# A change to a kernel

A Trainium2 kernel in raw Bass. Each change is traced through the code before it is run; then its result is given, and at the end why.

## The inputs

From the reference program:

~~~python
D_MODEL = 1024
BATCH = 1
SEQ = 256
DEPTH = 1
D_MIX = D_MODEL
HEAD_DIM = 64
MLSTM_HEADS = (D_MIX // 2) // HEAD_DIM
MOBA_HEADS = (D_MIX // 2) // HEAD_DIM
MLSTM_WIDTH = MLSTM_HEADS * HEAD_DIM
MOBA_WIDTH = MOBA_HEADS * HEAD_DIM
MLSTM_CHUNK = 128
CONV_WIDTH = 4
MOBA_BLOCK = 256
MOBA_TOPK = 3
MOBA_Q_CHUNK = 64
N_EXPERTS = 32
TOP_K = 4
D_FF = D_MODEL
SWIGLU_LIMIT = 7.0
SWIGLU_ALPHA = 1.702
PLE_DIM = 256
RMS_EPS = 1e-6
PROJ_COLS = 4 * MLSTM_WIDTH + 2 * MLSTM_HEADS + 3 * MOBA_WIDTH
kernel_name = "hymba_mlstm_moba_moe_block"
_drawn_inputs = setup_inputs
def setup_inputs(seed: int = 0) -> dict:
    key = jax.random.key(seed)
    ks = jax.random.split(key, 24)
    L = DEPTH
    def nrm(k, shape, scale):
        return jax.random.normal(k, shape, jnp.float32) * scale
    return {
        "x": nrm(ks[0], (BATCH, SEQ, D_MODEL), 1.0),
        "p": nrm(ks[1], (DEPTH, BATCH, SEQ, PLE_DIM), 1.0),
        "mix_norm_g": 1.0 + nrm(ks[2], (L, D_MODEL), 0.02),
        "w_in": nrm(ks[3], (L, D_MODEL, PROJ_COLS), D_MODEL ** -0.5),
        "conv_w": nrm(ks[4], (L, CONV_WIDTH, 2 * MLSTM_WIDTH), CONV_WIDTH ** -0.5),
        "conv_b": nrm(ks[5], (L, 2 * MLSTM_WIDTH), 0.02),
        "igate_b": nrm(ks[6], (L, MLSTM_HEADS), 0.1),
        "fgate_b": jnp.linspace(3.0, 6.0, MLSTM_HEADS, dtype=jnp.float32) + nrm(ks[7], (L, MLSTM_HEADS), 0.1),
        "mlstm_head_g": 1.0 + nrm(ks[8], (L, MLSTM_HEADS, HEAD_DIM), 0.02),
        "q_norm_g": 1.0 + nrm(ks[9], (L, HEAD_DIM), 0.02),
        "k_norm_g": 1.0 + nrm(ks[10], (L, HEAD_DIM), 0.02),
        "w_out": nrm(ks[11], (L, D_MIX, D_MODEL), D_MIX ** -0.5),
        "ffn_norm_g": 1.0 + nrm(ks[12], (L, D_MODEL), 0.02),
        "w_router": nrm(ks[13], (L, D_MODEL, N_EXPERTS), D_MODEL ** -0.5),
        "b_router": nrm(ks[14], (L, N_EXPERTS), 0.01),
        "w_gate_up": nrm(ks[15], (L, N_EXPERTS, D_MODEL, 2 * D_FF), D_MODEL ** -0.5),
        "b_gate_up": nrm(ks[16], (L, N_EXPERTS, 2 * D_FF), 0.02),
        "w_down": nrm(ks[17], (L, N_EXPERTS, D_FF, D_MODEL), D_FF ** -0.5),
        "b_down": nrm(ks[18], (L, N_EXPERTS, D_MODEL), 0.02),
        "ple_norm_g": 1.0 + nrm(ks[19], (L, D_MODEL), 0.02),
        "w_ple_gate": nrm(ks[20], (L, D_MODEL, D_MODEL), D_MODEL ** -0.5),
        "w_ple_proj": nrm(ks[21], (L, PLE_DIM, D_MODEL), PLE_DIM ** -0.5),
    }
def setup_inputs(seed=0):
    import zlib
    import numpy as np
    out = dict(_drawn_inputs(seed))
    spreads = {}
    factors = {'igate_b': 64.0,
     'q_norm_g': 4.822,
     'b_gate_up': 5.928,
     'b_down': 6.833,
     'ple_norm_g': 46.166}
    for name, (base, spread) in spreads.items():
        noise = np.random.default_rng([zlib.crc32(name.encode()), seed]).standard_normal(out[name].shape)
        drawn = base * np.exp(spread * noise) if base else spread * noise
        out[name] = __import__('jax').numpy.asarray(drawn.astype(out[name].dtype))
    for name, factor in factors.items():
        out[name] = (out[name] * factor).astype(out[name].dtype)
    return out
~~~

## The kernel

This version passes the check below. Parts that the changes do not touch are left out, as marked.

~~~python
from contextlib import ExitStack
import concourse.bass as bass
from concourse import mybir
F32 = mybir.dt.float32
I32 = mybir.dt.int32
U32 = mybir.dt.uint32
ALU = mybir.AluOpType
ACT = mybir.ActivationFunctionType
AX = mybir.AxisListType
P = 128
EPS = 1e-6
LIMIT = 7.0
# ... lines 13 to 17 left out
def hybrid_layer(nc, x, p, mix_norm_g, w_in, conv_w, conv_b, igate_b, fgate_b, mlstm_head_g, q_norm_g,
                 k_norm_g, w_out, ffn_norm_g, w_router, b_router, w_gate_up, b_gate_up, w_down, b_down,
                 ple_norm_g, w_ple_gate, w_ple_proj, out):
    S, D = x.shape[1:]
# ... lines 22 to 24 left out
    K = D // P
    TT = S // P
    W = H * DH
    CONV = conv_w.shape[1]
    PAIRS = E // 2
    NB = 512
    HALVES = D // NB
    IG = 4 * W
    MB = IG + 2 * H
    SECTIONS = [MB, MB + W, MB + 2 * W, 0, W, 2 * W, 3 * W]
# ... lines 35 to 51 left out
    TRI = P + S
    ROWS = 10
    QUADS = TT * HALVES
    ROUNDS = PAIRS + 1
    assert S == 2 * P and D == 2 * NB and W == NB and 2 * DH == P and PLE == 2 * P and E == 32
# ... lines 57 to 74 left out
    with ctx:
        def sb(name, shape, dt=F32):
            return ctx.enter_context(nc.sbuf_tensor(name, shape, dt))
        def sem(name):
            return ctx.enter_context(nc.semaphore(name))
        hu = ctx.enter_context(nc.psum_tensor("hu", [P, 4, NB], F32))
        po = ctx.enter_context(nc.psum_tensor("po", [P, 2, NB], F32))
        aux = ctx.enter_context(nc.psum_tensor("aux", [P, 2, NB], F32))
        ring = sb("ring", [P, RING, 4096])
        ident = sb("ident", [P, P])
        iota_e = sb("iota_e", [P, E])
# ... lines 86 to 91 stand in the diff
        sel_part = sb("sel_part", [P, E])
        eps_t = sb("eps_t", [P, 1])
        bias = sb("bias", [P, D])
        xt = sb("xt", [P, TT, D])
        big1 = sb("big1", [P, TT * D])
        pt_in = sb("pt_in", [P, TT, PLE])
        num_xg = sb("num_xg", [P, TT * H * (DH + 1) + K * P])
        early = sb("early", [P, 3 * 2 * TRI + 5 * S])
        stat = sb("stat", [P, 64])
        acol = sb("acol", [P, TT, H])
        emc = sb("emc", [P, TT, H])
        negmax = sb("negmax", [P, 2, 2])
        psum_ = sb("psum_", [P, 2, 2])
        lg = sb("lg", [P, TT, E])
        top = sb("top", [P, TT, 8])
        topi = sb("topi", [P, TT, 8], U32)
        topf = sb("topf", [P, TT, 8])
        mask = sb("mask", [P, TT, E])
        gates = sb("gates", [P, TT, E])
        posm = sb("posm", [P, TT, E + 2])
        cnt = sb("cnt", [P, 8])
        npass_i = sb("npass_i", [1, 1], I32)
# ... lines 114 to 122 left out
        tri, before, ones, dist, small = (const(n) for n in (P, P, P, TRI, 256))
        VX = TT * H * (DH + 1)
        hT = ring[:, 6, 0:K * S].rearrange("p (k s) -> p k s", k=K)
        big3 = ring[:, 6, K * S:2 * K * S]
        vx = ring[:, 7, 0:VX].rearrange("p (t h d) -> p t h d", t=TT, h=H)
        vb = ring[:, 7, VX:VX + TT * W].rearrange("p (t n) -> p t n", t=TT)
        og = ring[:, 7, VX + TT * W:VX + 2 * TT * W].rearrange("p (t n) -> p t n", t=TT)
        mixT = ring[:, 8, 0:K * S].rearrange("p (k s) -> p k s", k=K)
        big2 = ring[:, 8, K * S:2 * K * S]
        num = num_xg[:, 0:VX].rearrange("p (t h d) -> p t h d", t=TT, h=H)
        w_if = ring[:, 7, VX:VX + K * 32].rearrange("p (k c) -> p k c", k=K)
        gpart = num_xg[:, 0:S]
# ... lines 135 to 140 stand in the diff
        bqT = big3.rearrange("p (k s) -> p k s", k=K)
        normed = ring[:, 8, 0:K * S].rearrange("p (i n) -> p i n", n=NB)
        xs = big1[:].rearrange("p (t d) -> p t d", t=TT)
        h2 = xs
        hm = xs
        expo, dmat, smat = (early[:, i * 2 * TRI:(i + 1) * 2 * TRI].rearrange("p (a b) -> p a b", a=2) for i in range(3))
# ... lines 147 to 152 stand in the diff
        gatesT = early[64:64 + E, 5 * S:6 * S]
        junk = early[:, 1536:1536 + NB]
        lpart = early[:, 2048:2048 + S]
        eq = early[:, 2304:2304 + S].rearrange("p (t e k) -> p t e k", t=TT, e=E)
        glu = early[:, 1536:1536 + NB]
        lin = early[:, 2048:2048 + NB]
        sig = early[:, 2560:2560 + NB]
        actT = early[:, 3072:3072 + NB].rearrange("p (f s) -> p f s", s=P)
        out_s = num_xg[:, 0:2 * NB].rearrange("p (e n) -> p e n", e=2)
        pT = pt_in[:].rearrange("p t n -> p (t n)").rearrange("p (k s) -> p k s", s=S)
        lin2 = ring[:, X3_SLOT, 0:TT * D].rearrange("p (t d) -> p t d", t=TT)
        y_junk = early[:, 2560:2560 + NB]
        x3T = ring[:, X3_SLOT, TT * D:TT * D + K * S].rearrange("p (k s) -> p k s", k=K)
        const_ready = sem("const_ready")
        zero_ready = sem("zero_ready")
# ... lines 168 to 173 stand in the diff
        ring_full = [sem(f"ring_full{i}") for i in range(RING)]
        chunk_done = sem("chunk_done")
        job_ps = sem("job_ps")
        gpart_ps = sem("gpart_ps")
        gpart_ready = sem("gpart_ready")
        ss_ready = sem("ss_ready")
# ... lines 180 to 189 left out
        lpart_ready = sem("lpart_ready")
        logit_ps = sem("logit_ps")
        route = sem("route")
        mask_ready = sem("mask_ready")
        negtop_ready = sem("negtop_ready")
        gates_ready = sem("gates_ready")
# ... lines 196 to 202 stand in the diff
        gate_ps = sem("gate_ps")
        gate_step = sem("gate_step")
        gate_act = sem("gate_act")
        gcol_ps = sem("gcol_ps")
        acol_ready = sem("acol_ready")
        emc_ready = sem("emc_ready")
# ... lines 209 to 275 left out
        w_in_k = w_in[0].rearrange("(k p) n -> p k n", p=P)
# ... lines 277 to 284 left out
        def slot(n, width, parts):
            return ring[:, PRE_SLOT[n], 0:parts * width].rearrange("p (k n) -> p k n", n=width)
        def wait_chunk(eng, n):
            eng.wait_ge(ring_full[PRE_SLOT[n]], 16 * PRE_SLOT[:n + 1].count(PRE_SLOT[n]))
# ... lines 289 to 321 left out
        QUAD_BANKS = [hu[:, 2, :], hu[:, 3, :], po[:, 0, :], po[:, 1, :]]
        X3_BANKS = [po[:, 1, :], hu[:, 0, :], hu[:, 2, :], hu[:, 3, :]]
        LAST_BANKS = [aux[:, 0, :], aux[:, 1, :], hu[:, 1, :], po[:, 0, :]]
        def quad(buf, q):
            return buf[:, q // HALVES, (q % HALVES) * NB:(q % HALVES + 1) * NB]
        negm_d = nc.dram_tensor("negm_scratch", (H, S), F32).ap()
        block = ctx.enter_context(nc.Block())
        @block.sync
        def _(sp):
            for tt in range(TT):
                sp.dma_start(xt[:, tt, :], x_src[:, tt, :]).then_inc(x_loaded[tt], 16)
            def load(n, dst, src):
# ... lines 334 to 340 stand in the diff
                load(n, slot(n, NB, K), w_in_k[:, :, SECTIONS[n]:SECTIONS[n] + NB])
                if n == 5:
                    sp.dma_start(pt_in[:], p_src).then_inc(late_loaded, 16)
                    sp.dma_start(g_head[:], mlstm_head_g[0].rearrange("h d -> (h d)")
                                 .rearrange("(o n) -> o n", o=1).to_broadcast([P, W])).then_inc(late_loaded, 16)
                    sp.dma_start(g_perm[:], ffn_norm_g[0].rearrange("(q k) -> q k", k=K)).then_inc(late_loaded, 16)
                    sp.dma_start(brb[:], b_router.to_broadcast([P, E])).then_inc(late_loaded, 16)
            load(CHUNK_WO_B, slot(CHUNK_WO_B, D, 4), w_out_k[:, 4:8, :])
            sp.dma_start(w_r[:], w_router[0].rearrange("(k p) e -> p k e", p=P)).then_inc(wr_loaded, 16)
            for j in range(2):
                sp.dma_start(bias[32 * j:32 * j + E, :], b_gate_up[0][:, j * D:(j + 1) * D]).then_inc(late_loaded, 16)
            sp.dma_start(bias[64:64 + E, :], b_down[0]).then_inc(late_loaded, 16)
            sp.wait_ge(negm_stored, 16)
            sp.dma_start(negbc.rearrange("p h s -> p (h s)"), negm_d.rearrange("h s -> (h s)").rearrange("(o n) -> o n", o=1)
                         .to_broadcast([P, H * S])).then_inc(negbc_loaded, 16)
            load(CHUNK_WO_A, slot(CHUNK_WO_A, D, 4), w_out_k[:, 0:4, :])
            def load_position(m):
                dst = ring[:, SLOT_OF[m], :]
                full = ring_full[SLOT_OF[m]]
                if AT[m] is None:
                    sp.dma_start(w_pp, w_pp_k).then_inc(full, 16)
# ... lines 362 to 365 left out
                if m in HALVED:
                    sp.dma_start(dst[:, 0:2 * D], src[:, 0:2 * D]).then_inc(half_loaded, 16)
                else:
                    sp.dma_start(dst, src).then_inc(full, 16)
            def load_second_half(m):
# ... lines 371 to 373 left out
                sp.dma_start(ring[:, SLOT_OF[m], 2 * D:4 * D], src[:, 2 * D:4 * D]).then_inc(ring_full[SLOT_OF[m]], 16)
            def refill(ps, m):
                if m == RING:
                    sp.wait_ge(half_done, ps + 1)
                else:
                    wait_released(sp, ps, occupant(m))
                load_position(m)
                if m == RING:
                    wait_released(sp, ps, occupant(m))
# ... lines 383 to 385 left out
            for m in range(RING):
                if m == 6:
                    sp.wait_ge(hm_ready, 2)
                elif m == 8:
                    sp.wait_ge(lpart_ps, TT)
                elif m == 9:
                    sp.wait_ge(pos_ps, TT)
                else:
                    sp.wait_ge(chunk_done, FREED[m])
# ... lines 395 to 397 left out
            sp.wait_ge(npass_ready, 1)
            npass = sp.value_load(npass_i[0:1, 0:1], min_val=1, max_val=S // SLOTS)
            with sp.If(npass > 1):
                with sp.Fori(1, npass) as ps:
                    for m in range(RING):
                        wait_released(sp, ps - 1, max(i for i in range(POSITIONS) if SLOT_OF[i] == SLOT_OF[m]))
# ... lines 404 to 406 left out
            for c in range(2):
                wait_released(sp, npass - 1, occupant(POSITIONS + c))
                sp.dma_start(final_slot(c, D, 4), w_pg_k[:, 4 * c:4 * c + 4, :]).then_inc(ring_full[SLOT_OF[POSITIONS + c]], 16)
            for q in range(QUADS):
                sp.wait_ge(fin_step, 2 * q + 2)
                sp.dma_start(quad(out_dst, q), quad(xs, q)).then_inc(stored, 16)
            sp.wait_ge(stored, 16 * TT * HALVES)
        @block.gpsimd
        def _(pool):
            g = nc.gpsimd
            g.memset(eps_t[:], EPS).then_inc(const_ready, 1)
            g.memset(rows, 0.0).then_inc(zero_ready, 1)
            g.memset(w_if, 0.0).then_inc(zero_ready, 1)
            g.memset(ident[:], 0.0).then_inc(zero_ready, 1)
            g.memset(sel_part[:], 0.0).then_inc(zero_ready, 1)
            pool.wait_ge(zero_ready, 4)
            g.affine_select(out=ident[:], in_=ident[:], compare_op=ALU.not_equal, fill=1.0, base=0,
                            pattern=[[-1, P]], channel_multiplier=1).then_inc(const_ready, 1)
            pool.wait_ge(const_ready, 2)
            for j in range(4):
                d = sel_part[32 * j:32 * j + 32, :]
                g.affine_select(out=d, in_=d, compare_op=ALU.not_equal, fill=1.0, base=0,
                                pattern=[[-1, E]], channel_multiplier=1).then_inc(const_ready, 1)
            pool.wait_ge(const_ready, 6)
            g.memset(zrow[:], 0.0).then_inc(const_ready, 1)
# ... lines 432 to 438 left out
            g.affine_select(out=dist[:, 0:P], in_=dist[:, 0:P], compare_op=ALU.is_ge, fill=MASKED, base=0,
                            pattern=[[-1, P]], channel_multiplier=1).then_inc(const_ready, 1)
            g.affine_select(out=dist[:, P:TRI], in_=dist[:, P:TRI], compare_op=ALU.is_ge, fill=MASKED, base=P,
                            pattern=[[-1, S]], channel_multiplier=1).then_inc(const_ready, 1)
            g.affine_select(out=tri[:], in_=tri[:], compare_op=ALU.is_ge, fill=0.0, base=0,
                            pattern=[[1, P]], channel_multiplier=-1).then_inc(const_ready, 1)
            g.affine_select(out=before[:], in_=before[:], compare_op=ALU.is_gt, fill=0.0, base=0,
                            pattern=[[1, P]], channel_multiplier=-1).then_inc(const_ready, 1)
            g.memset(ones[:], 1.0).then_inc(const_ready, 1)
            g.memset(vx[:, :, :, DH:DH + 1], 1.0).then_inc(const_ready, 1)
            g.iota(iota_e[:], pattern=[[1, E]], base=0, channel_multiplier=0,
                   allow_small_or_imprecise_dtypes=True).then_inc(const_ready, 1)
            g.iota(iota_s[:], pattern=[[1, SLOTS]], base=1, channel_multiplier=0,
                   allow_small_or_imprecise_dtypes=True).then_inc(const_ready, 1)
            def mask_decay(h):
                pool.wait_ge(dmat_ready, h + 1)
                d = decays[:, h % 4, :].rearrange("p (b s) -> p b s", b=3)[:, 0:3:2, :]
                g.tensor_tensor(d, d, tri[:].rearrange("p (o s) -> p o s", o=1).to_broadcast([P, 2, P]),
                                ALU.mult).then_inc(dmask_ready, 1)
            def head_squares(grp):
                pool.wait_ge(post_step, POST * grp + 4)
                c = grp * S
                g.tensor_tensor(hm[:, :, W + c:W + c + S], hm[:, :, c:c + S], hm[:, :, c:c + S], ALU.mult)\
                 .then_inc(post_sq, 1)
            def output_gain(tt):
                pool.wait_ge(og_ready, tt + 1)
                g.tensor_tensor(og[:, tt, :], og[:, tt, :], g_head[:], ALU.mult).then_inc(ogg_ready, 1)
# ... lines 466 to 475 left out
            pool.wait_ge(cols_ready, 1)
            g.tensor_tensor(w_r[:], w_r[:], cols[:, :, 9:10].to_broadcast([P, K, E]), ALU.mult).then_inc(wr_ready, 1)
        @block.tensor
        def _(pe):
            mm = nc.tensor.matmul
            tr = nc.tensor.transpose
# ... lines 482 to 492 left out
            def job(j):
# ... lines 494 to 499 left out
                if j < J_QK or j >= J_V:
                    tt = j % 2
                    for k in range(K):
                        last = mm(bank, hT[:, k, tt * P:(tt + 1) * P], slot(n, NB, K)[:, k, :],
                                  start=(k == 0), stop=(k == K - 1))
                else:
                    ct = (j - J_QK) % 4
                    for k in range(K):
                        last = mm(bank[:, 0:S], slot(n, NB, K)[:, k, ct * P:(ct + 1) * P], hT[:, k, :],
                                  start=(k == 0), stop=(k == K - 1))
                done_job(j, last)
            def w_out_part(q, ks):
                tt, b = divmod(q, HALVES)
                for k in ks:
                    n = CHUNK_WO_B if k >= 4 else CHUNK_WO_A
                    last = mm(hu[:, q, :], mixT[:, k, tt * P:(tt + 1) * P], slot(n, D, 4)[:, k % 4, b * NB:(b + 1) * NB],
# ... lines 516 to 533 stand in the diff
            pe.wait_ge(hT_act, 8)
            pe.wait_ge(hT_dve, 2)
            for k in range(K):
                c = 32 * (k % 4)
# ... lines 538 to 550 stand in the diff
            def norm_transposes(i):
                pe.wait_ge(normed_ready, i + 1)
                if i >= 2:
                    pe.wait_ge(bqT_ready, i - 1)
                elif i == 0:
                    pe.wait_ge(gate_step, GATE_STEPS)
                for j in range(4):
                    last = tr(aux[:, i % 2, j * P:(j + 1) * P], normed[:, i % 2, j * P:(j + 1) * P], ident[:])
                last.then_inc(normT_ps, 1)
            for j in range(1, 5):
# ... lines 561 to 566 stand in the diff
                    last.then_inc(gcol_ps, 1)
            job(5)
            def head_rows(h):
                return slice(DH * (h % 2), DH * (h % 2) + DH)
            def moba_scores(i):
                if i == 0:
# ... lines 573 to 575 left out
                for tt, (lo, hi) in enumerate(((0, P), (P, TRI))):
                    for h in (2 * i, 2 * i + 1):
                        r = head_rows(h)
                        q, k = bqT[r, h // 2, :], bqT[r, 4 + h // 2, :]
                        last = mm(po[:, h % 2, lo:hi], q[:, tt * P:(tt + 1) * P], k[:, 0:hi - lo], start=True, stop=True)
                last.then_inc(bscore_ps, 1)
            def moba_transposes(h):
# ... lines 583 to 588 left out
                for b in range(3):
                    last = tr((aux[:, 0, :] if h % 2 else hu[:, 2, :])[:, b * P:(b + 1) * P],
                              smat[:, h % 2, b * P:(b + 1) * P], ident[:])
                last.then_inc(pnT_ps, 1)
            def moba_values(i):
# ... lines 594 to 598 left out
                bank = aux[:, 1, :] if i % 2 else hu[:, 3, :]
                for tt, (lo, hi) in enumerate(((0, S), (S, TRI))):
                    for h in (2 * i, 2 * i + 1):
                        last = mm(bank[head_rows(h), tt * P:S], vb[:, tt, h * DH:(h + 1) * DH], dmat[:, h % 2, lo:hi],
# ... lines 603 to 614 left out
            def mlstm_scores(i):
                pe.wait_ge(qk_ready, K)
                if i == 0:
                    pe.wait_ge(const_ready, CONSTS)
# ... lines 619 to 627 left out
            def mlstm_num(h):
# ... lines 629 to 639 left out
                mm(bank[:, n:2 * n], s[:, S:TRI], vx[:, 1, h, :], start=False, stop=True).then_inc(num_ps, 1)
# ... lines 641 to 678 left out
            for k in range(PLE // P):
                for tt in range(TT):
                    last = tr(aux[:, 1, k * S + tt * P:k * S + tt * P + P], pt_in[:, tt, k * P:(k + 1) * P], ident[:])
# ... lines 682 to 686 left out
            def quad_transposes(q, bank):
                for j in range(4):
                    last = tr(bank[:, j * P:(j + 1) * P], quad(xt, q)[:, j * P:(j + 1) * P], ident[:])
                last.then_inc(xq_ps, 1)
            def logit_parts(tt):
                pe.wait_ge(xq_ready, HALVES * (tt + 1))
                for k in range(K):
                    c = 32 * (k % 4)
                    last = mm(aux[c:c + E, tt, 0:P], w_r[:, k, :], x2T[:, k, tt * P:(tt + 1) * P], start=(k < 4),
                              stop=(k >= 4), skip_group_check=True)
                last.then_inc(lpart_ps, 1)
            def logits(tt):
                pe.wait_ge(lpart_ready, tt + 1)
                mm(aux[:, tt, P:P + E], lpart[:, tt * P:(tt + 1) * P], sel_part[:], start=True, stop=True).then_inc(logit_ps, 1)
            def gather_part(tt, c, first):
                for k in range(4 * c, 4 * c + 4):
                    last = mm(hu[:, 2 + c, (k % 4) * P:(k % 4 + 1) * P], h2[:, tt, k * P:(k + 1) * P],
# ... lines 704 to 706 left out
            def counts(tt):
                pe.wait_ge(mask_ready, tt + 1)
                if tt == 0:
                    pe.wait_ge(hmT_ready, 2)
                    mm(po[:, 0, 0:E], before[:], mask[:, 0, :], start=True, stop=True).then_inc(pos_ps, 1)
                    for b in range(2):
                        mm(po[:, 1, b * E:(b + 1) * E], ones[:], mask[:, 0, :], start=(b == 0), stop=False, skip_group_check=True)
                else:
                    for b in range(2):
                        last = mm(po[:, 1, b * E:(b + 1) * E], (ones if b else before)[:], mask[:, 1, :], start=False, stop=True,
# ... lines 717 to 730 left out
            quad_transposes(2, hu[:, 2, :])
            w_out_part(3, range(2, 4)).then_inc(chunk_done, 1)
            counts(0)
            pe.wait_ge(y_done, 4)
            quad_transposes(3, hu[:, 3, :])
            pe.wait_ge(pT_ready, 1)
# ... lines 737 to 748 stand in the diff
                for k in range(4 * c, 4 * c + 4):
                    for tt in range(TT):
                        last = mm(bank[:, (k % 4) * P:(k % 4 + 1) * P], h2[:, tt, k * P:(k + 1) * P],
                                  onehot[:, tt, :, :].rearrange("p e s -> p (e s)"), start=(tt == 0), stop=(tt == TT - 1))
                last.then_inc(xg_ps, 1)
            def scatter_expert(q, e, bank):
                tt, n = divmod(q, HALVES)
                r = slice(n * SLOTS, (n + 1) * SLOTS)
                return mm(bank, ghotT[r, e, tt * P:(tt + 1) * P], out_s[r, e, :], start=(e == 0), stop=(e == 1))
            def scatter(tt):
                for e in range(2):
                    for n in range(HALVES):
                        last = scatter_expert(HALVES * tt + n, e, aux[:, n, :])
                last.then_inc(scatter_ps, 1)
            def ple(q):
                tt, n = divmod(q, HALVES)
                for k in range(PLE // P):
                    last = mm(aux[:, n, :], pT[:, k, tt * P:(tt + 1) * P], w_pp[:, k, n * NB:(n + 1) * NB],
                              start=(k == 0), stop=(k == PLE // P - 1))
                last.then_inc(ple_ps, 1)
            def expert_rows(part, expert):
                return sel_part[32 * part:32 * part + E, expert:expert + 1].to_broadcast([E, SLOTS])
            def up_bias(e, expert):
                for b in range(2):
                    for n in range(HALVES):
                        mm(hu[n * SLOTS:(n + 1) * SLOTS, 2 * e + b, :], expert_rows(b, expert),
                           bias[32 * b:32 * b + E, n * NB:(n + 1) * NB], start=False, stop=False, skip_group_check=True)
            def up_block(e, w, k):
                for b in range(2):
                    for n in range(HALVES):
                        o = k % 2 * 2 * D + b * D + n * NB
                        last = mm(hu[n * SLOTS:(n + 1) * SLOTS, 2 * e + b, :], xg[:, k, e * SLOTS:(e + 1) * SLOTS],
                                  w[:, o:o + NB], start=(k == 0), stop=(k == K - 1), skip_group_check=True)
                return last
            def act_transposes():
                for f in range(4):
                    last = tr(po[:, 1, f * P:(f + 1) * P], glu[:, f:NB:4], ident[:])
                last.then_inc(actT_ps, 1)
            def gate_rows():
                for tt in range(TT):
                    last = mm(aux[64:64 + E, 0, tt * P:(tt + 1) * P], gates[:, tt, :], ident[:], start=True, stop=True)
                last.then_inc(gatesT_ps, 1)
            def bias_y(tt):
                for n in range(HALVES):
                    last = mm(aux[:, n, :], gatesT[:, tt * P:(tt + 1) * P], bias[64:64 + E, n * NB:(n + 1) * NB],
                              start=True, stop=True)
                last.then_inc(scatter_ps, 1)
            def down_rows(h, w, bank, fs):
                for f in fs:
                    for n in range(HALVES):
                        o = f * D + n * NB
                        last = mm(bank[n * SLOTS:(n + 1) * SLOTS, :], actT[:, f, h * SLOTS:(h + 1) * SLOTS], w[:, o:o + NB],
# ... lines 801 to 804 left out
            with pe.Fori(0, npass) as ps:
                for pair in range(PAIRS):
# ... lines 807 to 864 left out
                    if pair < PAIRS - 1:
# ... lines 866 to 891 left out
                        for c in range(2):
                            gather_half(c, aux[:, c, :])
# ... lines 894 to 926 left out
            for q in range(QUADS):
                tt, n = divmod(q, HALVES)
                for k in range(K):
                    if q == 0 and k % 4 == 0:
                        wait_final_chunk(pe, npass, k // 4)
                    if n == 0 and k == 0:
                        pe.wait_ge(hT_act, 12 + 4 * tt)
                    if n == 0 and k == 4:
                        pe.wait_ge(hT_dve, 6 + 4 * tt)
                    last = mm(LAST_BANKS[q], x3T[:, k, tt * P:(tt + 1) * P],
                              final_slot(k // 4, D, 4)[:, k % 4, n * NB:(n + 1) * NB],
                              start=(k == 0), stop=(k == K - 1))
                last.then_inc(fin_ps, 1)
        @block.vector
        def _(dve):
            v = nc.vector
            def rstd(i):
                dve.wait_ge(root_ready, i + 1)
# ... lines 945 to 963 stand in the diff
                v.tensor_reduce(ss, xs[:, i % 2, 0:W].rearrange("p (h d) -> p h d", h=H), AX.X, ALU.add).then_inc(nstat, 1)
                dve.wait_ge(nroot, i + 1)
                v.reciprocal(small[:, 3 * H:4 * H], small[:, 2 * H:3 * H]).then_inc(nstat, 1)
                dve.wait_ge(nstat, 2 * i + 2)
                if i >= 2:
                    dve.wait_ge(normT_ps, i - 1)
                v.tensor_tensor(normed[:, i % 2, :].rearrange("p (h d) -> p h d", h=H),
                                hu[:, i % 2, :].rearrange("p (h d) -> p h d", h=H),
                                small[:, 3 * H:4 * H].rearrange("p (h o) -> p h o", o=1).to_broadcast([P, H, DH]),
                                ALU.mult).then_inc(normed_ready, 1)
            def normed_transposed(i):
                dve.wait_ge(normT_ps, i + 1)
                j, tt = 4 * (i // 2), i % 2
                v.tensor_scalar(bqT[:, j:j + 4, tt * P:(tt + 1) * P],
                                aux[:, i % 2, :].rearrange("p (j t) -> p j t", j=4),
                                cols[:, 0, 7 + i // 2:8 + i // 2], DH ** -0.5 if i < 2 else 1.0,
                                ALU.mult, ALU.mult).then_inc(bqT_ready, 1)
            normed_half(0)
            dve.wait_ge(gate_ps, 1)
            dve.wait_ge(const_ready, 7)
# ... lines 984 to 988 left out
            gate(v.tensor_scalar(fpre, aux[0:H, 0, S:2 * S], fg_bias[:, 0:1], None, ALU.add))
            gate(v.tensor_scalar(fneg, fpre, -1.0, None, ALU.mult))
# ... lines 991 to 995 left out
            gate(v.scalar_tensor_tensor(out=arow[:], in0=aux[0:H, 0, 0:S], scalar=ig_bias[:, 0:1], in1=blog,
                                        op0=ALU.add, op1=ALU.subtract))
            gate(v.tensor_tensor_scan(mrow[:], zrow[:], arow[:], 0.0, ALU.add, ALU.max))
            gate(v.tensor_scalar(negm[:], mrow[:], -1.0, None, ALU.mult))
            gate(v.scalar_tensor_tensor(out=negmt[:], in0=mrow[:], scalar=-1.0, in1=blog,
                                        op0=ALU.mult, op1=ALU.subtract))
# ... lines 1002 to 1009 left out
            def moba_max(h):
# ... lines 1011 to 1013 left out
                v.scalar_tensor_tensor(out=b, in0=dist[:], scalar=slope, in1=po[:, h % 2, 0:TRI],
                                       op0=ALU.mult, op1=ALU.add).then_inc(bias_ready, 1)
# ... lines 1016 to 1018 left out
            dve.wait_ge(const_ready, CONSTS)
            def normalised(h):
# ... lines 1021 to 1024 left out
                for tt, (lo, hi) in enumerate(((0, P), (P, TRI))):
                    v.tensor_scalar(smat[:, h % 2, lo:hi], smat[:, h % 2, lo:hi], inv[:, tt:tt + 1], None,
                                    ALU.mult).then_inc(pn_ready, 1)
            def convolved(h):
# ... lines 1029 to 1032 left out
                for back in range(1, CONV):
                    dve.wait_ge(conv_step, CONV * h + back)
                    v.scalar_tensor_tensor(out=qkT[:, h, back:S], in0=src[:, 0:S - back],
                                           scalar=cols[:, h, 5 - back:6 - back], in1=qkT[:, h, back:S],
                                           op0=ALU.mult, op1=ALU.add).then_inc(conv_step, 1)
# ... lines 1038 to 1047 left out
            def residual(q):
# ... lines 1049 to 1052 left out
                v.tensor_tensor(quad(xt, q), quad(xt, q), hu[:, q, :], ALU.add).then_inc(y_done, 1)
# ... lines 1054 to 1058 left out
            def mlstm_output(grp):
# ... lines 1060 to 1081 left out
                v.tensor_tensor(h3, h3, g3, ALU.mult).then_inc(hm_ready, 1)
# ... lines 1083 to 1088 left out
            def tile_rstd(tt):
                dve.wait_ge(ss_ready, TT + HALVES * (tt + 1))
                c = 24 + 2 * tt
                v.tensor_tensor(stat[:, 2 + tt:3 + tt], stat[:, c:c + 1], stat[:, c + 1:c + 2], ALU.add).then_inc(sum_ready, 1)
                rstd(TT + tt)
            def route_tile(tt):
# ... lines 1095 to 1106 left out
                v.tensor_scalar(stat[:, 32 + tt:33 + tt], top[:, tt, 0:1], -1.0, None, ALU.mult).then_inc(negtop_ready, 1)
# ... lines 1108 to 1124 left out
            def weighted_scores(h):
# ... lines 1126 to 1129 left out
                v.scalar_tensor_tensor(out=smat[:, h % 2, :], in0=po[:, h % 2, 0:TRI], scalar=DH ** -0.5,
                                       in1=decays[:, h % 4, :], op0=ALU.mult, op1=ALU.mult).then_inc(smat_ready, 1)
# ... lines 1132 to 1165 left out
            def gathered(count, banks):
                for c in range(2):
                    dve.wait_ge(xg_ps, count + (c + 1))
                    v.tensor_tensor(xg[:, 4 * c:4 * c + 4, :], banks[:, c, :].rearrange("p (k s) -> p k s", k=4),
                                    g_perm[:, 4 * c:4 * c + 4].rearrange("p (k o) -> p k o", o=1).to_broadcast([P, 4, P]),
                                    ALU.mult).then_inc(xg_ready, 1)
# ... lines 1172 to 1180 left out
            def add_y(tt, banks):
                for n in range(HALVES):
                    q = tt * HALVES + n
                    v.tensor_tensor(quad(xt, q), quad(xt, q), banks[q], ALU.add).then_inc(y_done, 1)
            dve.wait_ge(npass_ready, 1)
            npass = dve.value_load(npass_i[0:1, 0:1], min_val=1, max_val=S // SLOTS)
            with dve.Fori(0, npass) as ps:
                for pair in range(PAIRS):
                    pairs = ps * PAIRS
                    experts = ps * (2 * PAIRS)
                    def activation(e):
                        n = 2 * pair + e
                        wait_part(dve, ps, pair, 0, e, 3)
                        if e:
                            dve.wait_ge(actT_ps, experts + n)
                        v.tensor_scalar(glu, hu[:, 2 * e, :], LIMIT, None, ALU.min).then_inc(glu_ready, 1)
                        v.tensor_scalar(lin, hu[:, 2 * e + 1, :], LIMIT, -LIMIT, ALU.min, ALU.max).then_inc(lin_ready, 1)
                        dve.wait_ge(sig_ready, experts + (n + 1))
                        v.tensor_tensor(glu, glu, sig, ALU.mult).then_inc(gated_ready, 1)
                        dve.wait_ge(lin_ready, experts + (n + 1))
                        dve.wait_ge(gated_ready, experts + (n + 1))
                        v.scalar_tensor_tensor(out=glu, in0=lin, scalar=1.0, in1=glu,
                                               op0=ALU.add, op1=ALU.mult).then_inc(act_ready, 1)
# ... lines 1204 to 1208 left out
                    for tt in range(TT):
                        last = v.tensor_tensor(ghot[:, tt, :, :, :],
                                               onehot[:, tt, :, :].rearrange("p e (r s) -> p e r s", r=1).to_broadcast([P, 2, 2, SLOTS]),
                                               gates[:, tt, 2 * pair:2 * pair + 2].rearrange("p (e r s) -> p e r s", r=1, s=1)
                                               .to_broadcast([P, 2, 2, SLOTS]), ALU.mult)
# ... lines 1214 to 1219 left out
                    for tt in range(TT):
                        dve.wait_ge(scatter_ps, ps * (TT * ROUNDS) + (pair * TT + tt + 1))
                        add_y(tt, [aux[:, 0, :], aux[:, 1, :]] * TT)
# ... lines 1223 to 1229 left out
                    gathered(ps * (2 * PAIRS) + (2 * pair + 2), hu[:, 2:4, :] if pair == PAIRS - 1 else aux)
# ... lines 1231 to 1237 left out
            def quad_columns(q):
                dve.wait_ge(xq_ps, QUADS + q + 1)
                for j in range(4):
                    k = 4 * (q % HALVES) + j
                    v.tensor_scalar(x3T[:, k, q // HALVES * P:(q // HALVES + 1) * P], X3_BANKS[q][:, j * P:(j + 1) * P],
                                    cols[:, k, 1:2], None, ALU.mult).then_inc(hT_dve, 1)
            for tt in range(TT):
                quad_columns(2 * tt + 1)
            for tt in range(TT):
                dve.wait_ge(ss_ready, 3 * TT + HALVES * (tt + 1))
                c = 28 + 2 * tt
                v.tensor_tensor(stat[:, 4 + tt:5 + tt], stat[:, c:c + 1], stat[:, c + 1:c + 2], ALU.add).then_inc(sum_ready, 1)
                rstd(2 * TT + tt)
            for q in range(QUADS):
# ... lines 1252 to 1254 left out
                v.tensor_tensor(quad(xs, q), quad(lin2, q), quad(ple_s, q), ALU.mult).then_inc(fin_step, 1)
                dve.wait_ge(fin_step, 2 * q + 1)
                v.tensor_tensor(quad(xs, q), quad(xs, q), quad(xt, q), ALU.add).then_inc(fin_step, 1)
        @block.scalar
        def _(act):
            a = nc.scalar
            def root(i, src, wait):
# ... lines 1262 to 1273 stand in the diff
            for r, g in ((7, q_norm_g), (8, k_norm_g)):
                for c in range(2):
                    act.dma_start(rows[r:r + 1, c * DH:(c + 1) * DH], g).then_inc(rows_loaded, 16)
            act.dma_start(rows[9:10, :], ffn_norm_g).then_inc(rows_loaded, 16)
            for tt in range(TT):
                act.wait_ge(x_loaded[tt], 16)
# ... lines 1280 to 1291 stand in the diff
                if i >= 2:
                    act.wait_ge(nstat, 2 * (i - 2) + 1)
                a.activation(xs[:, i % 2, 0:W], hu[:, i % 2, :], ACT.Square).then_inc(sq_ready, 1)
                act.wait_ge(nstat, 2 * i + 1)
                a.activation(small[:, 2 * H:3 * H], small[:, 0:H], ACT.Sqrt, scale=1.0 / DH, bias=eps_t[:]).then_inc(nroot, 1)
                if i == 0:
# ... lines 1298 to 1314 left out
            def moba_pair(i):
                act.wait_ge(bo_ps, i + 1)
                a.copy(mixT[:, 4 + i, :], (aux[:, 1, :] if i % 2 else hu[:, 3, :])[:, 0:S]).then_inc(bo_ready, 1)
            def probabilities_transposed(h):
# ... lines 1319 to 1321 left out
                a.copy(dmat[:, h % 2, :], (aux[:, 0, :] if h % 2 else hu[:, 2, :])[:, 0:TRI]).then_inc(pnT_ready, 1)
# ... lines 1323 to 1334 left out
            act.wait_ge(const_ready, CONSTS)
# ... lines 1336 to 1341 left out
            def numerator(h):
                act.wait_ge(num_ps, h + 1)
                a.copy(num[:, :, h, :], aux[:, h % 2, 0:2 * (DH + 1)].rearrange("p (t d) -> p t d", t=TT)).then_inc(num_ready, 1)
# ... lines 1345 to 1347 left out
            def head_roots(grp):
                act.wait_ge(post_step, POST * grp + 5)
                a.activation(small[:, 88:96], small[:, 80:88], ACT.Sqrt, scale=1.0 / DH, bias=eps_t[:]).then_inc(post_act, 1)
# ... lines 1351 to 1377 left out
            a.copy(pT.rearrange("p k s -> p (k s)"), aux[:, 1, :]).then_inc(pT_ready, 1)
            def quad_squares(q, col, buf):
                act.wait_ge(ss_ready, TT + col - 24)
                a.activation(buf, quad(xt, q), ACT.Square, accum_out=stat[:, col:col + 1]).then_inc(ss_ready, 1)
            def quad_columns_x2(q):
                act.wait_ge(xq_ps, q + 1)
                tt, n = divmod(q, HALVES)
                a.copy(x2T[:, 4 * n:4 * n + 4, tt * P:(tt + 1) * P], hu[:, q, :].rearrange("p (j t) -> p j t", j=4))\
                 .then_inc(xq_ready, 1)
            def logit_rows(tt):
                act.wait_ge(lpart_ps, tt + 1)
                a.copy(lpart[:, tt * P:(tt + 1) * P], aux[:, tt, 0:P]).then_inc(lpart_ready, 1)
# ... lines 1390 to 1396 stand in the diff
            x2_squares(0)
            quad_columns_x2(0)
            x2_squares(1)
            root(TT, stat[:, 2:3], True)
            quad_columns_x2(1)
            logit_rows(0)
# ... lines 1403 to 1407 left out
            root(TT + 1, stat[:, 3:4], True)
            logit_rows(1)
            tile_h2(1)
            for tt in range(TT):
                act.wait_ge(negtop_ready, tt + 1)
                a.activation(gates[:, tt, :], lg[:, tt, :], ACT.Exp, bias=stat[:, 32 + tt:33 + tt]).then_inc(route_exp, 1)
            act.wait_ge(npass_ready, 1)
            npass = act.value_load(npass_i[0:1, 0:1], min_val=1, max_val=S // SLOTS)
            with act.Fori(0, npass) as ps:
                for pair in range(PAIRS):
                    pairs = ps * PAIRS
                    experts = ps * (2 * PAIRS)
                    def sigmoid(e):
                        act.wait_ge(glu_ready, experts + (2 * pair + e + 1))
                        a.activation(sig, glu, ACT.Sigmoid, scale=ALPHA).then_inc(sig_ready, 1)
# ... lines 1423 to 1428 left out
                    def ple_quad(q):
                        act.wait_ge(ple_ps, ps * QUADS + (q + 1))
                        a.copy(quad(ple_s, q), aux[:, q % HALVES, :]).then_inc(ple_ready, 1)
# ... lines 1432 to 1435 left out
                    if pair == 0:
                        act.wait_ge(gatesT_ps, ps + 1)
                        a.copy(gatesT, aux[64:64 + E, 0, 0:S]).then_inc(gatesT_ready, 1)
# ... lines 1439 to 1454 left out
            def quad_columns_x3(tt):
                q = 2 * tt
                act.wait_ge(xq_ps, QUADS + q + 1)
                for j in range(4):
                    a.activation(x3T[:, j, tt * P:(tt + 1) * P], X3_BANKS[q][:, j * P:(j + 1) * P], ACT.Copy,
                                 scale=cols[:, j, 1:2]).then_inc(hT_act, 1)
# ... lines 1461 to 1471 left out
            for q in range(QUADS):
# ... lines 1473 to 1475 left out
                a.activation(quad(lin2, q), LAST_BANKS[q], ACT.Sigmoid,
                             scale=stat[:, 16 + 2 * TT + tt:17 + 2 * TT + tt]).then_inc(fin_sig, 1)
# ... lines 1478 to 1494 left out
~~~

## The check

Each version is built for the chip and then run in the instruction-level simulator with its race detector on. The run must end, and the outputs must be finite and agree with the reference within bounds. A version can fail by a data race, a semaphore race, a deadlock, NaN or inf, wrong values, a read of memory that it has not written, or a refusal by the build. The simulator fills memory that was never written with NaN and refuses most reads of bytes that still belong to an earlier tile.

## Change 1, to the kernel above

~~~diff
--- before.py
+++ after.py
@@ -86,6 +86,7 @@
         iota_s = sb("iota_s", [P, SLOTS])
         cols = sb("cols", [P, K, ROWS])
         g_perm = sb("g_perm", [P, K])
+        g_mix = sb("g_mix", [P, K])
         brb = sb("brb", [P, E])
         ig_bias = sb("ig_bias", [H, 1])
         fg_bias = sb("fg_bias", [H, 1])
@@ -135,6 +136,7 @@
         w_pp = ring[:, SLOT_OF[PLE_AT], 0:PLE // P * D].rearrange("p (k n) -> p k n", n=D)
         ple_s = ring[:, SLOT_OF[PLE_AT], PLE // P * D:PLE // P * D + TT * D].rearrange("p (t d) -> p t d", t=TT)
         rows = big3[0:ROWS, 0:D]
+        mix_row = big3[32:33, 0:D]
         fpre, fneg, fln, blog = (big3[0:H, D + i * S:D + (i + 1) * S] for i in range(4))
         qkT = big2.rearrange("p (k s) -> p k s", k=K)
         x2T = qkT
@@ -147,6 +149,7 @@
         decays = early[:, 0:2 * 2 * TRI].rearrange("p (a b) -> p a b", a=4)
         arow, mrow, negm, negmt, zrow = (early[0:H, 6 * TRI + i * S:6 * TRI + (i + 1) * S] for i in range(5))
         xg = num_xg[:, VX:VX + K * P].rearrange("p (k s) -> p k s", k=K)
+        diag = early[:, 0:TT * P].rearrange("p (t q) -> p t q", t=TT)
         onehot = early[:, 0:S].rearrange("p (t e s) -> p t e s", t=TT, e=2)
         ghot = early[:, S:3 * S].rearrange("p (t e r s) -> p t e r s", t=TT, e=2, r=2)
         ghotT = early[:, 3 * S:5 * S].rearrange("p (e t) -> p e t", e=2)
@@ -168,6 +171,10 @@
         x_loaded = [sem(f"x_loaded{t}") for t in range(TT)]
         wr_loaded = sem("wr_loaded")
         rows_loaded = sem("rows_loaded")
+        mix_loaded = sem("mix_loaded")
+        first_loaded = sem("first_loaded")
+        mix_ps = sem("mix_ps")
+        mix_ready = sem("mix_ready")
         small_loaded = sem("small_loaded")
         late_loaded = sem("late_loaded")
         wo_ps = sem("wo_ps")
@@ -196,7 +203,8 @@
         pos_ps = sem("pos_ps")
         cols_ps = sem("cols_ps")
         cols_ready = sem("cols_ready")
-        xs_ready = sem("xs_ready")
+        diag_ready = sem("diag_ready")
+        h2_ready = sem("h2_ready")
         xT_ps = sem("xT_ps")
         hT_act = sem("hT_act")
         hT_dve = sem("hT_dve")
@@ -334,7 +342,8 @@
                 if n >= 6:
                     sp.wait_ge(chunk_done, n - 6 + 1)
                 sp.dma_start(dst, src).then_inc(ring_full[PRE_SLOT[n]], 16)
-            load(0, slot(0, NB, K), w_in_k[:, :, SECTIONS[0]:SECTIONS[0] + NB])
+            sp.dma_start(slot(0, NB, K)[:, 0:4, :], w_in_k[:, 0:4, SECTIONS[0]:SECTIONS[0] + NB]).then_inc(first_loaded, 16)
+            load(0, slot(0, NB, K)[:, 4:K, :], w_in_k[:, 4:K, SECTIONS[0]:SECTIONS[0] + NB])
             sp.wait_ge(zero_ready, 2)
             sp.dma_start(w_if[:, :, 0:2 * H], w_in_k[:, :, IG:IG + 2 * H]).then_inc(small_loaded, 16)
             for n in range(1, len(SECTIONS)):
@@ -516,18 +525,20 @@
                               start=(k == 4), stop=(k == 3))
                 return last
             pe.wait_ge(const_ready, 2)
-            pe.wait_ge(rows_loaded, 16 * 9)
+            pe.wait_ge(mix_loaded, 16)
             for k in range(K):
-                last = tr(aux[:, 0, k * ROWS:(k + 1) * ROWS], rows[:, k * P:(k + 1) * P], ident[0:ROWS, 0:ROWS])
-            last.then_inc(cols_ps, 1)
+                last = tr(aux[:, 0, k:k + 1], mix_row[:, k * P:(k + 1) * P], ident[32:33, 32:33])
+            last.then_inc(mix_ps, 1)
             for tt in range(TT):
-                pe.wait_ge(xs_ready, tt + 1)
+                pe.wait_ge(x_loaded[tt], 16)
+                pe.wait_ge(diag_ready, tt + 1)
                 for k in range(K):
-                    last = tr(QUAD_BANKS[2 * tt + k // 4][:, (k % 4) * P:(k % 4 + 1) * P], xs[:, tt, k * P:(k + 1) * P], ident[:])
+                    last = mm(QUAD_BANKS[2 * tt + k // 4][:, (k % 4) * P:(k % 4 + 1) * P], xt[:, tt, k * P:(k + 1) * P],
+                              diag[:, tt, :], start=True, stop=True)
                     if k % 4 == 3:
                         last.then_inc(xT_ps, 1)
-            wait_chunk(pe, 0)
-            pe.wait_ge(hT_act, 4)
+            pe.wait_ge(first_loaded, 16)
+            pe.wait_ge(hT_dve, 1)
             for k in range(4):
                 mm(hu[:, 0, :], hT[:, k, 0:P], slot(0, NB, K)[:, k, :], start=(k == 0), stop=False, skip_group_check=True)
             pe.wait_ge(small_loaded, 16 * 3)
@@ -538,13 +549,18 @@
                 last = mm(aux[c:c + 32, 1, 0:S], w_if[:, k, :], hT[:, k, :], start=(k < 4), stop=(k >= 4),
                           skip_group_check=True)
             last.then_inc(gpart_ps, 1)
+            pe.wait_ge(rows_loaded, 16 * 8)
+            for k in range(K):
+                last = tr(hu[:, 2, k * ROWS:(k + 1) * ROWS], rows[:, k * P:(k + 1) * P], ident[0:ROWS, 0:ROWS])
+            last.then_inc(cols_ps, 1)
+            wait_chunk(pe, 0)
             for k in range(4, K):
                 last = mm(hu[:, 0, :], hT[:, k, 0:P], slot(0, NB, K)[:, k, :], start=False, stop=(k == K - 1),
                           skip_group_check=True)
             done_job(0, last)
             pe.wait_ge(gpart_ready, 1)
             pe.wait_ge(const_ready, 6)
-            pe.wait_ge(cols_ready, 1)
+            pe.wait_ge(mix_ready, 1)
             for gi in range(2):
                 last = mm(aux[0:H, 0, gi * S:(gi + 1) * S], sel_part[:, gi * H:(gi + 1) * H], gpart, start=True, stop=True)
             last.then_inc(gate_ps, 1)
@@ -561,6 +577,7 @@
                 job(j)
                 norm_transposes(j - 1)
                 if j == 1:
+                    pe.wait_ge(cols_ready, 1)
                     for c, src in enumerate((arow, negmt)):
                         for tt in range(TT):
                             last = tr(hu[:, 2 + c, tt * H:(tt + 1) * H], src[:, tt * P:(tt + 1) * P], ident[0:H, 0:H])
@@ -737,12 +754,12 @@
             logit_parts(1)
             logits(1)
             pe.wait_ge(onehot_ready, 1)
-            pe.wait_ge(xs_ready, TT + 1)
+            pe.wait_ge(h2_ready, 1)
             for c in range(2):
                 gather_part(0, c, True)
             counts(1)
             pe.wait_ge(onehot_ready, 2)
-            pe.wait_ge(xs_ready, 2 * TT)
+            pe.wait_ge(h2_ready, TT)
             for c in range(2):
                 gather_part(1, c, False).then_inc(xg_ps, 1)
             def gather_half(c, bank):
@@ -945,19 +962,23 @@
                 v.reciprocal(stat[:, 16 + i:17 + i], stat[:, 8 + i:9 + i]).then_inc(rstd_ready, 1)
                 dve.wait_ge(rstd_ready, i + 1)
                 return stat[:, 16 + i:17 + i]
+            dve.wait_ge(const_ready, 2)
             for tt in range(TT):
                 r = rstd(tt)
-                v.tensor_scalar(xs[:, tt, :], xt[:, tt, :], r, None, ALU.mult).then_inc(xs_ready, 1)
+                v.tensor_scalar(diag[:, tt, :], ident[:], r, None, ALU.mult).then_inc(diag_ready, 1)
                 if tt == 0:
-                    dve.wait_ge(cols_ps, 1)
-                    v.tensor_copy(cols[:].rearrange("p k r -> p (k r)"), aux[:, 0, 0:K * ROWS]).then_inc(cols_ready, 1)
-            dve.wait_ge(cols_ready, 1)
+                    dve.wait_ge(mix_ps, 1)
+                    v.tensor_copy(g_mix[:], aux[:, 0, 0:K]).then_inc(mix_ready, 1)
+            dve.wait_ge(mix_ready, 1)
             for tt in range(TT):
-                dve.wait_ge(xT_ps, 2 * tt + 2)
-                v.tensor_tensor(hT[:, 4:K, tt * P:(tt + 1) * P], QUAD_BANKS[2 * tt + 1].rearrange("p (k t) -> p k t", k=4),
-                                cols[:, 4:K, 0:1].to_broadcast([P, 4, P]), ALU.mult).then_inc(hT_dve, 1)
+                dve.wait_ge(xT_ps, 2 * tt + 1)
+                v.tensor_tensor(hT[:, 0:4, tt * P:(tt + 1) * P], QUAD_BANKS[2 * tt].rearrange("p (k t) -> p k t", k=4),
+                                g_mix[:, 0:4].rearrange("p (k o) -> p k o", o=1).to_broadcast([P, 4, P]), ALU.mult).then_inc(hT_dve, 1)
             dve.wait_ge(gpart_ps, 1)
             v.tensor_copy(gpart, aux[:, 1, 0:S]).then_inc(gpart_ready, 1)
+            dve.wait_ge(cols_ps, 1)
+            v.tensor_copy(cols[:].rearrange("p k r -> p (k r)"), hu[:, 2, 0:K * ROWS]).then_inc(cols_ready, 1)
+            dve.wait_ge(cols_ready, 1)
             def normed_half(i):
                 ss = small[:, 0:H]
                 dve.wait_ge(sq_ready, i + 1)
@@ -1262,12 +1283,12 @@
                 if wait:
                     act.wait_ge(sum_ready, i - 1)
                 a.activation(stat[:, 8 + i:9 + i], src, ACT.Sqrt, scale=1.0 / D, bias=eps_t[:]).then_inc(root_ready, 1)
+            act.dma_start(mix_row, mix_norm_g).then_inc(mix_loaded, 16)
             act.dma_start(ig_bias[:], igate_b.rearrange("o h -> h o")).then_inc(small_loaded, 16)
             act.dma_start(fg_bias[:], fgate_b.rearrange("o h -> h o")).then_inc(small_loaded, 16)
             act.wait_ge(const_ready, 1)
             a.activation(emc[:, 0, 0:1], eps_t[:], ACT.Sqrt).then_inc(root_warm, 1)
             act.wait_ge(zero_ready, 1)
-            act.dma_start(rows[0:1, :], mix_norm_g).then_inc(rows_loaded, 16)
             act.dma_start(rows[1:2, :], ple_norm_g).then_inc(rows_loaded, 16)
             act.dma_start(rows[2:2 + CONV, :], conv_w[0]).then_inc(rows_loaded, 16)
             act.dma_start(rows[6:7, :], conv_b).then_inc(rows_loaded, 16)
@@ -1280,12 +1301,12 @@
                 a.activation(xs[:, tt, :], xt[:, tt, :], ACT.Square, accum_out=stat[:, tt:tt + 1]).then_inc(ss_ready, 1)
                 act.wait_ge(ss_ready, tt + 1)
                 root(tt, stat[:, tt:tt + 1], False)
-            act.wait_ge(cols_ready, 1)
+            act.wait_ge(mix_ready, 1)
             for tt in range(TT):
-                act.wait_ge(xT_ps, 2 * tt + 1)
-                for k in range(4):
-                    a.activation(hT[:, k, tt * P:(tt + 1) * P], QUAD_BANKS[2 * tt][:, k * P:(k + 1) * P], ACT.Copy,
-                                 scale=cols[:, k, 0:1]).then_inc(hT_act, 1)
+                act.wait_ge(xT_ps, 2 * tt + 2)
+                for k in range(4, K):
+                    a.activation(hT[:, k, tt * P:(tt + 1) * P], QUAD_BANKS[2 * tt + 1][:, (k - 4) * P:(k - 3) * P], ACT.Copy,
+                                 scale=g_mix[:, k:k + 1]).then_inc(hT_act, 1)
             act.wait_ge(root_warm, 1)
             for i in range(4):
                 wait_job(act, J_NORM + i)
@@ -1390,7 +1411,7 @@
             def tile_h2(tt):
                 act.wait_ge(rstd_ready, TT + tt + 1)
                 a.activation(h2[:, tt, :].rearrange("p (k q) -> p k q", k=K), xt[:, tt, :].rearrange("p (q k) -> p k q", k=K),
-                             ACT.Copy, scale=stat[:, 16 + TT + tt:17 + TT + tt]).then_inc(xs_ready, 1)
+                             ACT.Copy, scale=stat[:, 16 + TT + tt:17 + TT + tt]).then_inc(h2_ready, 1)
             def x2_squares(q):
                 act.wait_ge(y_done, q + 1)
                 quad_squares(q, 24 + q, junk)
~~~

### Trace

**Step 1. The diff, hunk by hunk.**
- New SBUF tensor `g_mix` [P, 8], 32 bytes per partition.
- New views: `mix_row = big3[32:33, 0:D]`, and `diag`, columns 0 to 255 of `early`, which `expo`, `decays` and `onehot` share.
- New semaphores `mix_loaded`, `first_loaded`, `mix_ps`, `mix_ready`, `diag_ready`, `h2_ready`; `xs_ready` is gone.
- SP: chunk 0 is split into k 0..3 on `first_loaded` and k 4..7 on `ring_full`.
- PE: transposes `mix_row` into `aux[:, 0, 0:8]`; matmuls of `xt` by `diag` replace the transposes of `xs`; the ten-row transposes move to `hu[:, 2, 0:80]`, after the gate partials; a `cols_ready` wait is added at j == 1; the gathers wait on `h2_ready`.
- DVE: writes `diag`, `g_mix` and hT k 0..3, and copies `cols` later.
- ACT: loads `mix_row`, drops row 0 of `rows`, writes hT k 4..7, and increments `h2_ready`.

**Step 2. Space.** With SLOTS 64 and ten ring slots (the indices reach 9), the ring is 163,840 bytes. The printed others, in bytes: ident, iota_e, iota_s, cols, g_perm, brb 1,376; two gate biases, sel_part, eps_t 140; bias 4,096; xt and big1 16,384; pt_in 2,048; num_xg 8,256; early 14,336; stat to npass_i 1,684. That gives 212,160, `g_mix` not counted, against about 212,800, so about 640 are left before padding. Lines 114 to 122 are left out, so the total is not confirmed. The growth is one 32-byte line; nothing printed shows it failing to fit.

**Step 3. mix_row.** Is it clear of `g.memset(rows, 0.0)`? That memset covers partitions 0..9, and `mix_row` is partition 32, so its DMA needs no zeroing. Its first reader waits `mix_loaded` 16, and one DMA gives 16. The transpose pairs a [1,128] operand at partition 32 with `ident[32:33, 32:33]`, the diagonal 1.0, at the same start; 32 is a legal row tile. `pe.wait_ge(const_ready, 2)` covers ident, because eps gives 1 and the select gives 2. The later overwriter is `bqT`, written by DVE after `normT_ps`, which the same PE queue raises afterwards. Values: `aux[:, 0, k]` holds g[k*128+p], matching `g_mix[:, k]`.

**Step 4. rows and cols.** How many DMAs raise `rows_loaded` now? Rows 1, 2..5 and 6 make three, rows 7 and 8 in two halves make four, and row 9 makes one: eight, matching `16 * 8`. Row 0 keeps the memset's zeros, so no NaN enters the transpose. Its old printed consumers, the hT multiplies, now read `g_mix`.

**Step 5. The scaled transpose.** `diag[:, tt, :]` is ident times rstd, so the matmul gives x.T @ diag: out[d, t] = x[t, d]·rstd[t], as before. DVE waits `const_ready` 2 for ident and rstd has its own wait. PE waits `x_loaded[tt]` 16 and `diag_ready` tt+1. Each of the four matmuls in a bank has start and stop both True. The Trainium skill's PSUM page says `first_mm` clears bits, not data, so neighbouring finished columns survive.

**Step 6. Could `diag` be overwritten early?** `expo` belongs to attention; the scores feeding it come from PE instructions issued after the diag matmuls, and `bscore_ps` orders the first use. `zrow` and `arow` start at column 2304. `onehot` is a routing product. Some writers of `expo` and `decays` are left out, but their printed data sources come later.

**Step 7. hT counters.** `xT_ps` goes 1 (hu2), 2 (hu3), 3 (po0), 4 (po1). DVE waits 1 and 3 and reads hu2 and po0; ACT waits 2 and 4 and reads hu3 and po1. `hT_dve` ends at 2 and `hT_act` at 8, so the final 6 + 4·tt and 12 + 4·tt still count properly. PE's first half needs k 0..3 of tt 0, which is `hT_dve` 1. The scale operands wait `mix_ready` on both engines, DVE's own read of `g_mix` included.

**Step 8. Chunk 0.** PE reads k 0..3 after `first_loaded` 16 and k 4..7 after `wait_chunk(pe, 0)`. Only one `ring_full` increment of 16 comes from this chunk, so later multiples hold. Both halves land before PE's `chunk_done` permits a reload. hu0 gets start at k = 0 only; the intervening writes go to aux1 and hu2, so its partial sum stays.

**Step 9. hu2 as the cols bank.** Is DVE finished with hu2 when PE rewrites it? `hT_dve` 2 is waited before the gate partials. DVE copies after `cols_ps`; the next printed hu2 write is the gcol transpose, now behind `cols_ready`. Job banks stand in left-out lines, but `normed_half(1)` reads hu1, fixing job 1 there. aux0 is rewritten by the gate matmuls only after `mix_ready`, and aux1 is separate.

**Step 10. The removed ACT wait on cols_ready.** Who orders ACT's later reads of `cols`? `quad_columns_x3` waits `xq_ps`, raised by PE long after PE's own `cols_ready` wait. Any ACT use of the q/k convolution jobs follows PE increments issued after j == 1. DVE waits `cols_ready` itself before `normed_transposed`, and Pool keeps its wait. The `i == 0` body on ACT is left out, so nothing is claimed about it.

**Step 11. xs and h2.** xs now gets only ACT's Square output early; ACT waits `ss_ready` tt+1, which orders the later Square into the same bytes. `h2_ready` counts 1 and 2 from `tile_h2`, and PE waits 1 and TT = 2, replacing 3 and 4.

**Step 12. A cycle?** DVE waits `mix_ps` after diag 0; PE raises it before needing diag. DVE waits `cols_ps` before `normed_half(0)`; PE reaches it needing hT and loads only, since `gpart_ready` is waited later. ACT needs `mix_ready` and `xT_ps`, neither depending on its own later work. All row DMAs are issued before ACT's first `x_loaded` wait. The chain is acyclic.

**Step 13. Weighing.** No fault follows from the printed lines. The riskiest new access is `cols` through hu2, closed by `pe.wait_ge(cols_ready, 1)` at j == 1, which also carries ACT's order. Remaining doubts are the left-out ACT lines and the tight SBUF total. The forecast is a pass.

Verdict before the run: it passes the check (chance of passing: 86 in 100).

### Result

The version passed the check. It also gave the right result on a Trainium2 chip.

## Why change 1 passed

A near version failed with a data race:

~~~text
PsumBankConflict: PSUM bank conflict (core 0): PE WRITE(aux) and the earlier DVE READ(aux) both use PSUM bank 7, partitions 0-31, and nothing orders them: the earlier instruction is DVE instruction #8 and engine PE is only synchronized with DVE instructions through #7.
Prior Instruction I-4991 : DVE TensorCopy wait:S[gpart_ps]>=1 out=[dt.float32@num_xg_set:[[2064, 128], [1, 256]]] in=[dt.float32@aux_set+512:[[1024, 128], [1, 256]]]  update:S[gpart_ready]++1
[cut]
~~~

From that version to this one:

~~~diff
--- before.py
+++ after.py
@@ -552,5 +552,5 @@
             pe.wait_ge(rows_loaded, 16 * 8)
             for k in range(K):
-                last = tr(aux[:, 1, S + k * ROWS:S + (k + 1) * ROWS], rows[:, k * P:(k + 1) * P], ident[0:ROWS, 0:ROWS])
+                last = tr(hu[:, 2, k * ROWS:(k + 1) * ROWS], rows[:, k * P:(k + 1) * P], ident[0:ROWS, 0:ROWS])
             last.then_inc(cols_ps, 1)
             wait_chunk(pe, 0)
@@ -571,6 +571,4 @@
                 elif i == 0:
                     pe.wait_ge(gate_step, GATE_STEPS)
-                else:
-                    pe.wait_ge(cols_ready, 1)
                 for j in range(4):
                     last = tr(aux[:, i % 2, j * P:(j + 1) * P], normed[:, i % 2, j * P:(j + 1) * P], ident[:])
@@ -580,4 +578,5 @@
                 norm_transposes(j - 1)
                 if j == 1:
+                    pe.wait_ge(cols_ready, 1)
                     for c, src in enumerate((arow, negmt)):
                         for tt in range(TT):
@@ -979,5 +978,5 @@
             v.tensor_copy(gpart, aux[:, 1, 0:S]).then_inc(gpart_ready, 1)
             dve.wait_ge(cols_ps, 1)
-            v.tensor_copy(cols[:].rearrange("p k r -> p (k r)"), aux[:, 1, S:S + K * ROWS]).then_inc(cols_ready, 1)
+            v.tensor_copy(cols[:].rearrange("p k r -> p (k r)"), hu[:, 2, 0:K * ROWS]).then_inc(cols_ready, 1)
             dve.wait_ge(cols_ready, 1)
             def normed_half(i):
~~~

The place most likely to break is the ten-row transpose, because it puts PE on a PSUM bank while DVE is still copying `gpart` from `aux[:, 1, 0:S]`.

The near version wrote `aux[:, 1, S + k * ROWS:S + (k + 1) * ROWS]` right after raising `gpart_ps`. The columns differ but the bank is the same, bank 7. The message names the DVE read, the `gpart` copy, as instruction #8. Counted from the printed code, #1 to #7 are two reciprocals, two `diag` writes, the `g_mix` copy and two hT multiplies. PE is synchronized through #7, which is `pe.wait_ge(hT_dve, 2)`. The PE instruction is cut from the message; the printed order leaves only that transpose, the one aux write that PE issues between raising `gpart_ps` and waiting on `gpart_ready`.

This version writes `hu[:, 2, ...]`. DVE's one printed earlier read of that bank is the first hT multiply, which the same `hT_dve` 2 covers. The `cols` copy then reads hu2, and the `pe.wait_ge(cols_ready, 1)` at `j == 1` holds the gcol transposes back. The kernel before the change transposed into `aux[:, 0, ...]` before the gate partials.

The deciding rule, one bank per quadrant whatever the columns, comes from the message and from the Trainium skill's PSUM page. The near version on a chip: not run.

The trace in hindsight. Step 9 decided it: it ordered both sides of hu2, with `hT_dve` 2 before the write and `cols_ready` after the copy.

Step 6 is false in one number: "`zrow` and `arow` start at column 2304". Only `arow` starts at 6 * 384 = 2304; `zrow`, index 4, starts at 2304 + 4 * 256 = 3328. Both lie past `diag`, so its conclusion stands.

Step 2 rested on left-out lines, and the definition of `const(n)` is not printed. Step 6 on the `expo` and `decays` writers, step 9 on job 1's bank and step 10 on ACT's use of `cols` also rested on left-out lines. The pass settles the space doubt and shows no race in that run.

To carry over. When a PE write is moved into a PSUM bank, check which semaphore tells PE that another engine's last read of that bank and quadrant has finished, even where the columns are disjoint.
